# A change to a kernel

A Trainium2 kernel in Tile. Each change is traced through the code before it is run; then its result is given, and at the end why.

## The reference

~~~python
import jax, jax.numpy as jnp
from jax import lax
import numpy as np
D_MODEL = 1024
BATCH = 1
SEQ = 2048
DEPTH = 1
HEAD_DIM = 64
ATTN_WIDTH = 3 * D_MODEL // 4
N_ATTN_HEADS = ATTN_WIDTH // HEAD_DIM
CONV_WIDTH = D_MODEL - ATTN_WIDTH
MIX_WIDTH = ATTN_WIDTH + CONV_WIDTH
IN_WIDTH = 4 * ATTN_WIDTH + 4 * CONV_WIDTH
CONV_K = 3
DILATED_PATTERNS = ((128, 1), (512, 4), (2048, 16))
BLOCK = 128
ROPE_THETA = 10000.0
NORM_EPS = 1e-6
kernel_name = "hybrid_dilated_attn_shortconv_layer"
def rmsnorm(x, g):
    xf = x.astype(jnp.float32)
    y = xf * lax.rsqrt(jnp.mean(xf * xf, axis=-1, keepdims=True) + NORM_EPS)
    return (y * g.astype(jnp.float32)).astype(x.dtype)
def rope(t, pos):
    half = t.shape[-1] // 2
    inv_freq = ROPE_THETA ** (-jnp.arange(half, dtype=jnp.float32) * 2.0 / t.shape[-1])
    ang = pos.astype(jnp.float32)[:, None] * inv_freq[None, :]
    cos = jnp.cos(ang)[None, :, None, :]
    sin = jnp.sin(ang)[None, :, None, :]
    tf = t.astype(jnp.float32)
    t1, t2 = tf[..., :half], tf[..., half:]
    out = jnp.concatenate([t1 * cos - t2 * sin, t2 * cos + t1 * sin], axis=-1)
    return out.astype(t.dtype)
def banded_window_attn(q, k, v, window_keys):
    N, L, H, hd = q.shape
    Lp = -(-L // BLOCK) * BLOCK
    padw = ((0, 0), (0, Lp - L), (0, 0), (0, 0))
    q, k, v = jnp.pad(q, padw), jnp.pad(k, padw), jnp.pad(v, padw)
    nb = Lp // BLOCK
    qb = q.reshape(N, nb, BLOCK, H, hd)
    kb = k.reshape(N, nb, BLOCK, H, hd)
    vb = v.reshape(N, nb, BLOCK, H, hd)
    shift = ((0, 0), (1, 0), (0, 0), (0, 0), (0, 0))
    kk = jnp.concatenate([jnp.pad(kb, shift)[:, :-1], kb], axis=2)
    vv = jnp.concatenate([jnp.pad(vb, shift)[:, :-1], vb], axis=2)
    s = jnp.einsum('nbqhd,nbkhd->nbhqk', qb, kk).astype(jnp.float32) * (hd ** -0.5)
    qi = jnp.arange(BLOCK)[:, None]
    kj = jnp.arange(2 * BLOCK)[None, :]
    dist = qi + BLOCK - kj
    key_abs = jnp.arange(nb)[:, None, None] * BLOCK + kj[None] - BLOCK
    valid = (dist >= 0)[None] & (dist <= window_keys)[None] & (key_abs >= 0)
    s = jnp.where(valid[None, :, None], s, -jnp.inf)
    m = jnp.max(s, axis=-1, keepdims=True)
    p = jnp.exp(s - m)
    den = jnp.sum(p, axis=-1, keepdims=True)
    lse = (m + jnp.log(den))[..., 0]
    o = jnp.einsum('nbhqk,nbkhd->nbqhd', (p / den).astype(v.dtype), vv)
    o = o.reshape(N, Lp, H, hd)[:, :L]
    lse = lse.transpose(0, 1, 3, 2).reshape(N, Lp, H)[:, :L]
    return o, lse
def dilated_window_attn(q, k, v, window, dilation):
    B, S, H, hd = q.shape
    L = S // dilation
    def to_res(t):
        return t.reshape(B, L, dilation, H, hd).transpose(0, 2, 1, 3, 4).reshape(B * dilation, L, H, hd)
    o, lse = banded_window_attn(to_res(q), to_res(k), to_res(v), window // dilation)
    o = o.reshape(B, dilation, L, H, hd).transpose(0, 2, 1, 3, 4).reshape(B, S, H, hd)
    lse = lse.reshape(B, dilation, L, H).transpose(0, 2, 1, 3).reshape(B, S, H)
    return o, lse
def causal_depthwise_conv(u, w):
    S = u.shape[1]
    up = jnp.pad(u, ((0, 0), (CONV_K - 1, 0), (0, 0)))
    y = up[:, 0:S] * w[0]
    for j in range(1, CONV_K):
        y = y + up[:, j:j + S] * w[j]
    return y
def setup_inputs(seed: int = 0) -> dict:
    key = jax.random.key(seed)
    ks = jax.random.split(key, 6)
    x = jax.random.normal(ks[0], (BATCH, SEQ, D_MODEL), jnp.float32)
    norm_pre_g = 1.0 + 0.01 * jax.random.normal(ks[1], (D_MODEL,), jnp.float32)
    w_in = jax.random.normal(ks[2], (D_MODEL, IN_WIDTH), jnp.float32) * D_MODEL ** -0.5
    conv_w = jax.random.normal(ks[3], (CONV_K, CONV_WIDTH), jnp.float32) * CONV_K ** -0.5
    w_out = jax.random.normal(ks[4], (MIX_WIDTH, D_MODEL), jnp.float32) * MIX_WIDTH ** -0.5
    norm_post_g = 1.0 + 0.01 * jax.random.normal(ks[5], (D_MODEL,), jnp.float32)
    return {"x": x, "norm_pre_g": norm_pre_g, "w_in": w_in, "conv_w": conv_w,
            "w_out": w_out, "norm_post_g": norm_post_g}
def reference(x, norm_pre_g, w_in, conv_w, w_out, norm_post_g):
    B, S, _ = x.shape
    pos = jnp.arange(S)
    for _layer in range(DEPTH):
        h = rmsnorm(x, norm_pre_g)
        z = jnp.einsum('bsd,de->bse', h, w_in)
        A, C = ATTN_WIDTH, CONV_WIDTH
        cuts = np.cumsum([A, A, A, A, C, C, C])
        q, k, v, g_attn, c_h, c_b, c_c, g_conv = jnp.split(z, cuts, axis=-1)
        q = rope(q.reshape(B, S, N_ATTN_HEADS, HEAD_DIM), pos)
        k = rope(k.reshape(B, S, N_ATTN_HEADS, HEAD_DIM), pos)
        v = v.reshape(B, S, N_ATTN_HEADS, HEAD_DIM)
        outs, lses = [], []
        for window, dilation in DILATED_PATTERNS:
            o_i, lse_i = dilated_window_attn(q, k, v, window, dilation)
            outs.append(o_i)
            lses.append(lse_i)
        mix_w = jax.nn.softmax(jnp.stack(lses, axis=0), axis=0)
        o = jnp.sum(mix_w[..., None] * jnp.stack(outs, axis=0).astype(jnp.float32), axis=0)
        attn_out = o.astype(x.dtype).reshape(B, S, ATTN_WIDTH) * jax.nn.silu(g_attn)
        conv_out = c_b * causal_depthwise_conv(c_c * c_h, conv_w.astype(x.dtype))
        conv_out = conv_out * jax.nn.silu(g_conv)
        mixed = jnp.concatenate([attn_out, conv_out], axis=-1)
        y = jnp.einsum('bse,ed->bsd', mixed, w_out)
        x = x + rmsnorm(y, norm_post_g)
    return x
_drawn_inputs = setup_inputs
def setup_inputs(seed=0):
    import zlib
    import numpy as np
    out = dict(_drawn_inputs(seed))
    spreads = {}
    factors = {'norm_pre_g': 3.561, 'norm_post_g': 7.66}
    for name, (base, spread) in spreads.items():
        noise = np.random.default_rng([zlib.crc32(name.encode()), seed]).standard_normal(out[name].shape)
        drawn = base * np.exp(spread * noise) if base else spread * noise
        out[name] = __import__('jax').numpy.asarray(drawn.astype(out[name].dtype))
    for name, factor in factors.items():
        out[name] = (out[name] * factor).astype(out[name].dtype)
    return out
~~~

## The kernel

This version passes the check below. Parts that the changes do not touch are left out, as marked.

~~~python
import heapq
from contextlib import ExitStack
import numpy as np
import concourse.bass as bass
import concourse.tile as tile
from concourse import mybir
from concourse._compat import with_exitstack
F32 = mybir.dt.float32
F32R = mybir.dt.float32r
I32 = mybir.dt.int32
AF = mybir.ActivationFunctionType
ALU = mybir.AluOpType
PSUM = bass.MemoryType.PSUM
DRAM = bass.MemoryType.DRAM
S, D, C = 2048, 1024, 512
KT = D // 128
NB = S // C
HD = 64
NEG = -1.0e30
EPS = 1e-6
def _constants():
# ... lines 22 to 26 left out
    rope = np.empty((NB, 128, 2, C), np.float32)
    cs = np.concatenate([cos, cos, cos, cos], 0).reshape(128, NB, C)
# ... lines 29 to 45 left out
    ident = np.eye(128, dtype=np.float32)
    return rope, np.ascontiguousarray(
        np.concatenate([ident, prev1, cur1, far, far, prev4, diag4], 1).astype(np.float32))
class Slot:
    __slots__ = ("ap", "free")
    def __init__(self, ap=None):
        self.ap, self.free = ap, 0.0
class Ring(list):
    def __init__(self, slots, ordered=True, eng="ACT"):
        super().__init__(slots)
        self.ordered, self.eng, self.made, self.given = ordered, eng, 0, 0
    def __add__(self, other):
        return Ring(list(self) + list(other), self.ordered)
class Tok:
    __slots__ = ("ring", "slot", "left", "end", "hist", "n")
    def __init__(self, ring):
        self.ring, self.slot, self.left, self.end, self.hist = ring, None, 0, 0.0, {}
        self.n = ring.made
        ring.made += 1
    @property
    def ap(self):
        return self.slot.ap
class Op:
    __slots__ = ("eng", "dur", "prio", "fn", "deps", "toks", "start", "end", "land", "wait", "outs", "ready", "n", "mode")
class Plan:
# ... lines 71 to 103 left out
    def add(self, eng, dur, prio, fn, r=(), w=(), after=(), land=6.0, mode=0):
        op = Op()
        op.eng, op.dur, op.prio, op.fn, op.toks = eng, dur, prio, fn, []
        op.start = op.end = None
        op.land = land if eng == "DMA" and dur else 0.0
        op.n, op.mode = len(self.ops), mode
        deps = set(after)
        for k in r:
            self._access(op, k, False, deps)
        for k in w:
            self._access(op, k, True, deps)
        deps.discard(op)
        op.deps = deps
        op.outs = []
        op.wait = len(deps)
        op.ready = 0.0
        for d in deps:
            d.outs.append(op)
        self.ops.append(op)
        return op
    def schedule(self):
# ... lines 125 to 134 left out
        while done < len(self.ops):
# ... lines 136 to 143 left out
            while again:
                again = False
                for e in engines:
# ... lines 147 to 149 left out
                    for kept in ((True, False) if mode[e] else (False,)):
                        skipped = []
                        while cand[e]:
# ... lines 153 to 157 left out
                            skipped.append(item)
# ... lines 159 to 173 left out
                    for k in o.toks:
                        k.left -= 1
                        k.end = max(k.end, o.end + self.lag(e, k.ring.eng))
# ... lines 177 to 179 left out
                    for q in o.outs:
                        q.ready = max(q.ready, o.end + self.lag(e, q.eng))
                        q.wait -= 1
                        if not q.wait:
                            heapq.heappush(cand[q.eng], (q.prio, q.n, q))
                            heapq.heappush(events, q.ready)
        return t
    def _take(self, op, t):
        got = []
        for k in op.toks:
            if k.slot is None:
                s = self._slot(k, t)
                if s is None:
                    for k, free in got:
                        k.slot.free, k.slot = free, None
                        k.ring.given -= 1
                    return False
                got.append((k, s.free))
                s.free, k.slot = float("inf"), s
                k.ring.given += 1
        return True
    @staticmethod
    def _slot(tok, t):
        best = None
        if tok.ring.ordered and tok.n != tok.ring.given:
            return None
        for s in tok.ring:
            if s.free <= t and (best is None or s.free < best.free):
                best = s
        return best
    def emit(self):
        for o in sorted(self.ops, key=lambda o: (o.start, o.n)):
            o.fn()
def mmt(n):
    return max(0.109, n / 2400.0 + 0.013)
def actt(n, psum=False, ptr=False):
    return n / 1200.0 + (0.05 if psum else 0.093) + (0.093 if ptr else 0.0)
HALF = 0.12
def dvet(n):
    return n / 960.0 + 0.067
def poolt(n):
    return n * 0.00239 + 0.25
# ... lines 222 to 228 stand in the diff
    vec, act, pool = nc.vector, nc.scalar, nc.gpsimd
    ctx.enter_context(tc.manual_schedule())
    pl = Plan()
    add = pl.add
    def f(ap):
        return ap.bitcast(F32)
    cp = ctx.enter_context(tc.tile_pool(name="const", bufs=1))
    dram = ctx.enter_context(tc.tile_pool(name="dram", bufs=1, space=DRAM))
    psum = ctx.enter_context(tc.tile_pool(name="psum", bufs=1, space=PSUM))
    def ring(pool_, name, n, shape, dt=F32, eng="ACT"):
        return Ring([Slot(pool_.tile(shape, dt, name=f"{name}{i}")) for i in range(n)], name != "st",
                    "PE" if pool_ is psum else eng)
    cst = cp.tile([128, 7 * 128], F32, name="cst")
# ... lines 242 to 249 stand in the diff
    e_d = [dram.tile([4, 32, 4, 4], F32, name=f"ed{i}") for i in range(2)]
    a_d = [dram.tile([32, 4, 128], F32, name=f"ad{i}") for i in range(2)]
    z_r = ring(psum, "z", 3, [128, C])
    st_r = ring(psum, "st", 5, [128, C])
    zc_r = Ring(list(z_r) + list(st_r)[:1], False, "PE")
    xp_r = ring(cp, "xt", 9, [128, 2, C], F32R, "STREAM")
# ... lines 256 to 265 stand in the diff
    ap_ = attn.enter_context(tc.tile_pool(name="attn", bufs=1))
    KK = [ap_.tile([128, 4, NB * 128], F32R, name=f"kk{i}") for i in range(2)]
    q_r = ring(ap_, "q", 1, [128, 2, C], F32R)
    q1_r = ring(ap_, "q1", 1, [128, 2, C], F32R)
    v2_r = ring(ap_, "v2", 5, [128, 4, 4, 64], F32R)
    v1_r = ring(ap_, "v1", 3, [128, 4, 256], F32R)
# ... lines 272 to 290 stand in the diff
        vec.tensor_scalar(t.bitcast(I32), a.bitcast(I32), 1, None, op0=ALU.logical_shift_right)
        vec.tensor_scalar(y.bitcast(I32), t.bitcast(I32), -1.0, float(0x5F3759DF), op0=ALU.mult, op1=ALU.add)
        for _ in range(3):
            vec.tensor_tensor(t, y, y, op=ALU.mult)
            vec.scalar_tensor_tensor(t, t, -0.5, a, op0=ALU.mult, op1=ALU.mult)
            vec.scalar_tensor_tensor(y, t, 1.5, y, op0=ALU.add, op1=ALU.mult)
    def rsqrt_root(s):
        a, y, t = s[:, 1:2], s[:, 2:3], s[:, 3:4]
        vec.reciprocal(y, t)
        vec.scalar_tensor_tensor(t, y, y, a, op0=ALU.mult, op1=ALU.mult)
        vec.tensor_scalar(t, t, -0.5, 1.5, op0=ALU.mult, op1=ALU.add)
        vec.tensor_tensor(y, y, t, op=ALU.mult)
        return y
    URG = -1.0e5
    W = {}
    def weights_in(grp, i):
        pr = (4 * grp - 1) * 100 + 50 + 6 * i if grp else -150 + 5 * i
        raw, w = Tok(raw_r), Tok(wp_r)
        if grp in (0, 7):
            W[grp, i] = w
            add("DMA", dmat(256), pr, lambda: nc.sync.dma_start(raw.ap, w_in[i, :, grp, :]), w=[raw])
        else:
            j, k = divmod(i, 4)
            W[grp, j, k] = w
            add("DMA", dmat(256), pr, lambda: nc.sync.dma_start(
                raw.ap.rearrange("p (k c) -> p k c", k=2),
                w_in[2 * k:2 * k + 2, :, grp, j * 256:(j + 1) * 256].rearrange("k p c -> p k c")), w=[raw])
# ... lines 318 to 376 stand in the diff
        u, up, last = Tok(u_r), U.get(i), Tok(last_r)
        U[i] = last
        if b == 0:
# ... lines 380 to 403 stand in the diff
        pe, pr = URG + n * 100, n * 100 + 60
        u = p * NB + b
        w = 128 * (b + 1)
        sl = slice(b * 128, (b + 1) * 128)
# ... lines 408 to 415 stand in the diff
            add("ACT", actt(C, True), pe + j, lambda s=s, z=zs[j], j=j: act.activation(
                s.ap, z.ap, AF.Copy, scale=-0.125 if j else 1.0), r=[zs[j]], w=[s])
            for a in (0, 32, 64, 96):
                add("DMA", 0.5, pe + j, lambda s=s, r=r, a=a: nc.sync.dma_start(r.ap[a:a + 32], s.ap[a ^ 32:(a ^ 32) + 32]),
# ... lines 420 to 427 stand in the diff
            for (o, a, t, i, al), e in zip(steps, engines):
                eng, dur = (vec, dvet(C)) if e == "DVE" else (pool, poolt(C))
                add(e, dur, pr, lambda o=o, a=a, i=i, eng=eng: eng.tensor_tensor(o.ap, a.ap, cs.ap[:, i], op=ALU.mult),
                    r=[cs], w=[o])
            e = engines[2]
            eng, dur = (vec, dvet(C)) if e == "DVE" else (pool, poolt(C))
            add(e, dur, pr, lambda: eng.tensor_tensor(s.ap, s.ap, r.ap, op=ALU.add), r=[r], w=[s])
            return s
        k = rotate("k", ("DVE", "DVE", "DVE"))
        key = ("kk", b)
        add("ACT", actt(C) + HALF, pr, lambda: act.copy(KK[0][:, :, sl], by_r(k.ap)), r=[k], w=[key + (0,)])
        add("DVE", dvet(C) + HALF, pr, lambda: vec.tensor_tensor(
            KK[1][:, :, sl], by_r(k.ap), f(KK[0][:, :, sl]), op=ALU.subtract), r=[k, key + (0,)], w=[key + (1,)])
        q = rotate("q", ("POOL", "DVE", "POOL"))
        Q, Q1 = Tok(q_r), Tok(q1_r)
        add("ACT", actt(C) + HALF, pr, lambda: act.copy(Q.ap[:, 0], q.ap), r=[q], w=[(Q, 0)])
        add("DVE", dvet(C) + HALF, pr, lambda: vec.tensor_tensor(Q.ap[:, 1], q.ap, f(Q.ap[:, 0]), op=ALU.subtract),
            r=[q, (Q, 0)], w=[(Q, 1)])
        for l in range(2):
            add("POOL", poolt(C) / 2, pr, lambda l=l: pool.tensor_copy(
# ... lines 448 to 450 left out
        ps, v2, v1 = Tok(st_r), Tok(v2_r), Tok(v1_r)
        V2[u], V1[u] = v2, v1
        def vt():
            for r in range(4):
                nc.tensor.transpose(ps.ap[:, r * 128:(r + 1) * 128], vz.ap[:, r * 128:(r + 1) * 128], ident)
        add("PE", 0.44, pr, vt, r=[vz, "cst"], w=[ps, (v2, "hold")])
        def src():
            return ps.ap.rearrange("p (r h d) -> p r h d", r=4, h=2)
        add("ACT", actt(C, True), pr + URG, lambda: act.copy(v2.ap[:, :, 0:4:3, :], src()), r=[ps], w=[(v2, 0)])
        for h in range(2):
            add("DVE", dvet(256), pr + URG, lambda h=h: vec.tensor_tensor(
                v2.ap[:, :, 1 + h, :], src()[:, :, h, :], f(v2.ap[:, :, 3 * h, :]), op=ALU.subtract),
                r=[ps, (v2, 0)], w=[(v2, 1 + h)])
        d, dk = v_d[u % 2], ("vd", u % 2)
        for g in range(4):
            add("DMA", 0.5, pr, lambda g=g: nc.sync.dma_start(
                d[g].rearrange("(r j) c -> j r c", r=4), f(v2.ap[32 * g:32 * g + 32]).rearrange("j r k d -> j r (k d)")),
                r=[v2], w=[dk + (g,)], land=3.8)
        add("DMA", dmat(512), pr, lambda: nc.sync.dma_start(f(v1.ap), d.rearrange("g i c -> i g c")),
            r=[dk + (g,) for g in range(4)], w=[v1], land=5.0)
        E, sm = Tok(e_r), Tok(sm_r)
        def s4(i, h=None):
            a = sm.ap[:, 16 * i:16 * i + 8].rearrange("p (h r) -> p h r", h=2)
# ... lines 474 to 476 left out
        def score4(r0):
            ps = [Tok(st_r), Tok(st_r)]
            def qk():
                for r in range(r0, r0 + per):
                    for x, (i, j) in enumerate(products):
                        for h, (lo, hi) in enumerate(halves):
                            mm(ps[h].ap[:, (r - r0) * w:(r - r0 + 1) * w], Q.ap[lo:lo + 64, i, r * 128:(r + 1) * 128],
                               KK[j][lo:lo + 64, r, 0:w], start=x == 0, stop=x == 2)
            def rest():
                for h in range(2):
                    P4 = P[h, 4]
                    for r in range(r0, r0 + per):
                        add("DVE", dvet(w) + 0.01, pr + URG, lambda h=h, r=r, P4=P4: vec.tensor_tensor_reduce(
                            P4.ap[:, r, 0:w], ps[h].ap[:, (r - r0) * w:(r - r0 + 1) * w], mask4[:, C - w:], 1.0, 3.0e38,
                            op0=ALU.add, op1=ALU.min, accum_out=s4(0, h)[:, r:r + 1]), r=[ps[h], "masks"], w=[(P4, r), (sm, ("m", h, r))])
                    for r in range(r0, r0 + per):
                        add("ACT", actt(w) + 0.19, pr, lambda h=h, r=r, P4=P4: act.activation(
                            P4.ap[:, r, 0:w], P4.ap[:, r, 0:w], AF.Exp, bias=s4(0, h)[:, r:r + 1], scale=-1.0,
                            accum_out=s4(1, h)[:, r:r + 1]), r=[(sm, ("m", h, r))], w=[(P4, r), (sm, ("d", h, r))])
            return (3 * per * mmt(w), qk, [Q] + [("kk", j, i) for j in range(b + 1) for i in range(2)],
                    ps + [(P[h, 4], "hold") for h in range(2)], rest)
        def score1(g0):
            ps = [Tok(st_r), Tok(st_r)]
# ... lines 500 to 509 left out
            def rest():
                for h in range(2):
                    P1 = P[h, 1]
                    for j, g in enumerate(lo):
                        add("DVE", dvet(256) + 0.01, pr + URG, lambda h=h, j=j, g=g, P1=P1: vec.tensor_tensor_reduce(
                            P1.ap[:, g, lo[g]:], ps[h].ap[:, j * 256 + lo[g]:(j + 1) * 256], mask1[:, lo[g]:], 1.0, 3.0e38,
                            op0=ALU.add, op1=ALU.min, accum_out=E.ap[:, g, h:h + 1]), r=[ps[h], "masks"], w=[(P1, g), (E, ("m", h, g))])
                    for g in lo:
                        add("ACT", actt(256 - lo[g]) + 0.19, pr, lambda h=h, g=g, P1=P1: act.activation(
                            P1.ap[:, g, lo[g]:], P1.ap[:, g, lo[g]:], AF.Exp, bias=E.ap[:, g, h:h + 1], scale=-1.0,
                            accum_out=E.ap[:, g, 2 + h:3 + h]), r=[(E, ("m", h, g))], w=[(P1, g), (E, ("d", h, g))])
            return (6 * mmt(256), qk, [Q1] + [("kk", j, i) for j in (max(b - 1, 0), b) for i in range(2)],
                    ps + [(P[h, 1], "hold") for h in range(2)], rest)
        def probs(h, kind, blk, O):
            ps, pt = Tok(st_r), Tok(pt_r)
            m = len(blk)
            pp = P[h, kind]
            def tr():
                for i, (a, c) in enumerate(blk):
                    nc.tensor.transpose(ps.ap[:, i * 128:(i + 1) * 128], pp.ap[:, a, c * 128:(c + 1) * 128], ident)
# ... lines 530 to 533 left out
            add("DVE", dvet(m * 128), pr + URG, lambda: vec.tensor_tensor(
                pt.ap[:, :m, 1, :], p4(), f(pt.ap[:, :m, 0, :]), op=ALU.subtract), r=[ps, (pt, 0)], w=[(pt, 1)])
# ... lines 536 to 551 left out
        UU = {}
        def gather(h, kind, half, O):
            lo, hi = halves[h]
            a, t = UU[kind]
# ... lines 556 to 559 left out
            add("ACT", actt(256, True) + HALF / 2, pr + URG, lambda: act.copy(cols(a, lo), o()[hi:hi + 64, 0]), r=[O], w=[(a, (h, half))])
            add("ACT", actt(256, True) + HALF / 2, pr + URG, lambda: act.copy(cols(t, lo), o()[lo:lo + 64, 1]), r=[O], w=[(t, (h, half))])
            add("DVE", dvet(256), pr + URG, lambda: vec.tensor_tensor(cols(a, lo), o()[lo:lo + 64, 0], cols(a, lo), op=ALU.add),
                r=[O], w=[(a, (h, half))])
        for h in range(2):
            P[h, 4], P[h, 1] = Tok(p4_r), Tok(p1_r)
        groups = [score4(r) for r in range(0, 4, per)] + [score1(g) for g in (0, 2)]
        for i in range(0, len(groups), 2):
            visit = groups[i:i + 2]
            add("PE", sum(g[0] for g in visit), pr, lambda visit=visit: [g[1]() for g in visit], r=[k for g in visit for k in g[2]],
                w=[k for g in visit for k in g[3]], after=x_last, mode=1)
            for g in visit:
                g[4]()
        for kind in (4, 1):
            for h in range(2):
# ... lines 575 to 578 left out
                if h == 0:
                    UU[kind] = Tok(uu_r), Tok(uu_r)
                O = [Tok(st_r), Tok(st_r)]
# ... lines 582 to 585 left out
                if h == 1:
                    a, t = UU[kind]
                    add("POOL", poolt(C), pr, lambda a=a, t=t: pool.tensor_tensor(a.ap, a.ap, t.ap, op=ALU.add), r=[t], w=[a])
        X = Tok(ex_r)
        ed, ek = e_d[u % 2], ("ed", u % 2)
        for r in range(4):
            add("DMA", 0.5, pr, lambda r=r: nc.sync.dma_start(
                ed[:, :, r].rearrange("g j c -> j g c"), E.ap[32 * r:32 * r + 32]), r=[E], w=[ek + (r,)], land=2.9)
        add("DMA", 0.5, pr, lambda: nc.sync.dma_start(
            X.ap.rearrange("p r c -> p (r c)"), ed.rearrange("g j r c -> (g j) (r c)")), r=[ek + (r,) for r in range(4)], w=[X], land=3.0)
        wk = Tok(sm_r)
        def view(o, n_=8):
            return wk.ap[:, o:o + 8].rearrange("p (h r) -> p h r", h=2)
        def w_a():
            m1 = X.ap[:, :, 0:2].rearrange("p r h -> p h r")
            vec.tensor_tensor(view(0), m1, s4(0), op=ALU.min)
            vec.tensor_tensor(view(8), view(0), m1, op=ALU.subtract)
            vec.tensor_tensor(view(16), view(0), s4(0), op=ALU.subtract)
        add("DVE", 1.2, pr, w_a, r=[X, sm], w=[wk])
        add("ACT", 0.24, pr, lambda: act.activation(wk.ap[:, 8:24], wk.ap[:, 8:24], AF.Exp), w=[wk])
        pa, ar, ab = Tok(pa_r), Tok(t1_r), Tok(ab_r)
        def w_b():
            d1 = X.ap[:, :, 2:4].rearrange("p r h -> p h r")
            vec.tensor_tensor(view(0), view(8), d1, op=ALU.mult)
            vec.tensor_tensor(view(24), view(16), s4(1), op=ALU.mult)
            vec.tensor_tensor(view(0), view(0), view(24), op=ALU.add)
            vec.reciprocal(view(0), view(0))
            for i in range(2):
                vec.scalar_tensor_tensor(pa.ap[:, :, i:4:2].rearrange("p r h -> p h r"), view(8 + 8 * i), 0.5, view(0),
                                         op0=ALU.mult, op1=ALU.mult)
            vec.transpose(ar.ap.rearrange("p a b -> p (a b)"), pa.ap.rearrange("p a b -> p (a b)"))
        add("DVE", 2.4, pr, w_b, r=[X, sm], w=[wk, pa, ar])
        ad, ak = a_d[u % 2], ("ad", u % 2)
        add("DMA", 0.5, pr, lambda: nc.sync.dma_start(
            ad.rearrange("c g f -> g c f"), ar.ap.rearrange("p a b -> p (a b)")), r=[ar], w=[ak], land=2.0)
        for h in range(2):
            add("DMA", 0.73, pr, lambda h=h: nc.sync.dma_start(
                ab.ap[64 * h:64 * h + 64].rearrange("p i g f -> p (i g f)"),
                ad[2 * h:2 * h + 2].rearrange("i g f -> (i g f)").unsqueeze(0).to_broadcast([64, 1024])),
                r=[ak], w=[(ab, h)], land=8.0)
        def rows(t):
            return t.ap.rearrange("p (r g j) -> p g r j", r=4, g=4)
        def tokens(t):
# ... lines 629 to 651 stand in the diff
        conv = grp in (0, 7)
        zs = [Tok(zc_r if conv else z_r) for _ in range(4)]
        if n >= NB:
            for kt in range(KT):
                x_stream(n, kt)
        for pair in ((range(4),) if conv else (range(2), range(2, 4))):
          for kt in range(KT):
            for j in pair:
              xt, w = XT[n, kt], W[grp, kt] if conv else W[grp, j // 2, kt // 2]
              def proj(j=j, kt=kt, xt=xt, w=w, z=zs[j], conv=conv):
                part = j if conv else kt % 2 * 2 + j % 2
                js = slice(part * 128, (part + 1) * 128)
                mm(z.ap, w.ap[:, 0, js], xt.ap[:, 0], start=kt == 0, stop=False)
                mm(z.ap, w.ap[:, 0, js], xt.ap[:, 1], start=False, stop=False)
                mm(z.ap, w.ap[:, 1, js], xt.ap[:, 0], start=False, stop=kt == KT - 1)
              add("PE", 3 * (mmt(C) + 0.003), n * 100 + 50 + (kt if conv else j // 2 * 4 + kt / 2), proj, r=[xt, w], w=[zs[j]])
        if grp in (0, 7):
            conv_unit(n, grp // 7, b, zs)
# ... lines 670 to 677 stand in the diff
        attn.close()
        op_ = ctx.enter_context(tc.tile_pool(name="outp", bufs=1))
# ... lines 680 to 687 stand in the diff
        for s, t in zip(mx_r, ring(op_, "mx", 2, [128, 2, C], F32R)):
            s.ap = t.ap
        for s, t in zip(ys_r, ring(op_, "ys", 4, [128, 8])):
            s.ap = t.ap
    xr_r, y_r, ys_r, mx_r = (Ring([Slot() for _ in range(k)]) for k in (2, 2, 4, 2))
    gate = add("DMA", 0.0, 3300, open_out, after=attn_last, w=["open"])
    add("DMA", dmat(512), 3301, lambda: nc.sync.dma_start(OUT["gpost"], g_post.to_broadcast([128, D])), w=["gpost"], after=[gate])
    for e in range(KT):
        for j in range(2):
            raw = Tok(or_r)
            dl = slice(j * C, (j + 1) * C)
            add("DMA", dmat(256), 3302 + e, lambda e=e, dl=dl, raw=raw: nc.sync.dma_start(raw.ap, w_out[e * 128:(e + 1) * 128, dl]),
                w=[raw], after=[gate])
            add("ACT", actt(C), 3302 + e, lambda e=e, dl=dl, raw=raw: act.copy(OUT["wo"][e][:, 0, dl], raw.ap), r=[raw], w=[("wo", e, j, 0)])
            add("DVE", dvet(C), 3302 + e, lambda e=e, dl=dl, raw=raw: vec.tensor_tensor(
                OUT["wo"][e][:, 1, dl], raw.ap, f(OUT["wo"][e][:, 0, dl]), op=ALU.subtract), r=[raw, ("wo", e, j, 0)], w=[("wo", e, j, 1)])
    ms_r = mx_r + wp_r
    for b in range(NB):
        MX = []
        for e in range(KT):
            pr = 3320 + 100 * b + e
            raw, m = Tok(or_r), Tok(ms_r)
            add("DMA", dmat(256), pr, lambda e=e, b=b, raw=raw: nc.sync.dma_start(raw.ap, mix_d[e][b]), r=[("mix", e, b)], w=[raw], after=[gate])
            add("ACT", actt(C), pr, lambda raw=raw, m=m: act.copy(m.ap[:, 0], raw.ap), r=[raw], w=[(m, 0)])
            add("DVE", dvet(C), pr, lambda raw=raw, m=m: vec.tensor_tensor(m.ap[:, 1], raw.ap, f(m.ap[:, 0]), op=ALU.subtract),
                r=[raw, (m, 0)], w=[(m, 1)])
            MX.append(m)
        for i in range(4):
            pr = 3400 + 100 * b + 20 * i
            t0 = slice(b * C + i, (b + 1) * C, 4)
            xr, y, sq = Tok(xr_r), Tok(y_r), Tok(ys_r)
            add("DMA", dmat(512), pr - 30, lambda t0=t0, xr=xr: nc.sync.dma_start(xr.ap, x[t0]), w=[xr], after=[gate])
            ys = [Tok(st_r) for _ in range(2)]
            for j in range(2):
                for e in range(KT):
                    def proj(e=e, j=j, m=MX[e], z=ys[j], i=i):
                        il, dl = slice(i * 128, (i + 1) * 128), slice(j * C, (j + 1) * C)
                        wo = OUT["wo"][e]
                        mm(z.ap, m.ap[:, 0, il], wo[:, 0, dl], start=e == 0, stop=False)
                        mm(z.ap, m.ap[:, 0, il], wo[:, 1, dl], start=False, stop=False)
                        mm(z.ap, m.ap[:, 1, il], wo[:, 0, dl], start=False, stop=e == KT - 1)
                    add("PE", 3 * mmt(C), pr + e + 8 * j, proj, r=[MX[e], ("wo", e, j, 0), ("wo", e, j, 1)], w=[ys[j]])
            for j in range(2):
                dl = slice(j * C, (j + 1) * C)
                add("ACT", actt(C, True) + 0.1, pr + URG, lambda dl=dl, j=j, z=ys[j], y=y, sq=sq: act.activation(
                    y.ap[:, dl], z.ap, AF.Square, accum_out=sq.ap[:, 4 + j:5 + j]), r=[ys[j]], w=[(sq, 4 + j), (y, j)])
                if j == 0:
                    add("DVE", 0.07, pr + URG, lambda sq=sq: vec.tensor_scalar(
                        sq.ap[:, 0:1], sq.ap[:, 4:5], 1.0 / D, EPS, op0=ALU.mult, op1=ALU.add), r=[(sq, 4)], w=[(sq, 0)])
                add("DVE", dvet(C), pr + URG + 1, lambda dl=dl, z=ys[j], y=y: vec.tensor_tensor(
                    y.ap[:, dl], z.ap, OUT["gpost"][:, dl], op=ALU.mult), r=[ys[j], "gpost"], w=[(y, j)])
            add("ACT", 0.2, pr + URG, lambda sq=sq: act.activation(
                sq.ap[:, 3:4], sq.ap[:, 5:6], AF.Sqrt, bias=sq.ap[:, 0:1], scale=1.0 / D), r=[(sq, 0), (sq, 5)], w=[(sq, 3)])
            add("DVE", 0.07, pr + URG, lambda sq=sq: vec.tensor_scalar(
                sq.ap[:, 1:2], sq.ap[:, 5:6], 1.0 / D, sq.ap[:, 0:1], op0=ALU.mult, op1=ALU.add), r=[(sq, 0), (sq, 5)], w=[(sq, 1)])
            add("DVE", 4 * 0.19, pr + URG, lambda sq=sq: rsqrt_root(sq.ap), w=[sq])
            for j in range(2):
                dl = slice(j * C, (j + 1) * C)
                add("DVE", dvet(C) + 0.07, pr + URG + 2, lambda dl=dl, y=y, xr=xr, sq=sq: vec.scalar_tensor_tensor(
                    y.ap[:, dl], y.ap[:, dl], sq.ap[:, 2:3], xr.ap[:, dl], op0=ALU.mult, op1=ALU.add), r=[xr, sq], w=[(y, j)])
                add("DMA", dmat(256), pr, lambda t0=t0, y=y, dl=dl: nc.sync.dma_start(out[t0, dl], y.ap[:, dl]), r=[(y, j)])
    hybrid_layer.planned = pl.schedule()
    hybrid_layer.plan = pl
    pl.emit()
def _layout(x, norm_pre_g, w_in, conv_w, w_out, norm_post_g):
    x, w_in, w_out = (np.asarray(a) for a in (x, w_in, w_out))
    w3 = w_in.reshape(KT, 128, 4096)
    a, c = 768, 256
    def cols(start):
        return w3[:, :, start:start + 128]
    groups = []
    for i in range(2):
        groups.append([4 * a + i * 128, 4 * a + 2 * c + i * 128, 4 * a + c + i * 128, 4 * a + 3 * c + i * 128])
    order = [groups[0]] + [[a + p * 128, p * 128, 2 * a + p * 128, 3 * a + p * 128] for p in range(6)] + [groups[1]]
    w = np.stack([np.concatenate([cols(s) for s in g], 2) for g in order], 2)
# ... lines 763 to 768 stand in the diff
        "g_pre": np.ascontiguousarray(np.asarray(norm_pre_g).reshape(KT, 128).T),
        "g_post": np.ascontiguousarray(np.asarray(norm_post_g).reshape(1, D)),
        "rope": rope,
        "consts": consts,
    }
def kernel(x, norm_pre_g, w_in, conv_w, w_out, norm_post_g):
    import concourse.bacc as bacc
    from concourse.bass_utils import run_bass_kernel_spmd
    nc = bacc.Bacc("TRN2", target_bir_lowering=False, num_devices=1)
    arrays = _layout(x, norm_pre_g, w_in, conv_w, w_out, norm_post_g)
    aps = {n: nc.dram_tensor(f"in_{n}", a.shape, mybir.dt.from_np(a.dtype), kind="ExternalInput").ap()
           for n, a in arrays.items()}
    out = nc.dram_tensor("out_0", (S, D), F32, kind="ExternalOutput").ap()
    with tile.TileContext(nc) as tc:
        hybrid_layer(tc, out=out, **aps)
    r = run_bass_kernel_spmd(nc, [{f"in_{n}": a for n, a in arrays.items()}], core_ids=[0])
    return r.results[0]["out_0"].reshape(1, S, D)
~~~

## The check

Each version is built for the chip and then run in the instruction-level simulator with its race detector on. The run must end, and the outputs must be finite and agree with the reference within bounds. A version can fail by a data race, a semaphore race, a deadlock, NaN or inf, wrong values, a read of memory that it has not written, or a refusal by the build. The simulator fills memory that was never written with NaN and refuses most reads of bytes that still belong to an earlier tile. Tile gives a tile its slot at its first write; tiles of one tag take their slots in the order in which the code first writes them, while other ready work may be reordered; a deadlock over slots is found when the kernel is built. The race detector takes semaphore waits and drains, with what follows from them, as order. Queue order serves between TensorE's matmuls and transposes, except in the row-tile case below; on another engine it does not order a compute instruction's write after an earlier compute instruction's read, whatever the distance. It also counts as data races, when nothing orders them, two engines on one PSUM bank and 32-partition quadrant, reads included; two matmuls from different row tiles of one tiling mode into one bank and quadrant; and two Pool instructions in which different Q7 cores both read or both write the same 16 partitions, the cores being counted from each operand's start partition. A wait on an engine's compute instruction covers its earlier compute instructions. Most reads of SBUF or PSUM bytes last written under another tensor's name are refused, padding included.

## Change 1, to the kernel above

~~~diff
--- before.py
+++ after.py
@@ -222,7 +222,7 @@
 def dmat(kb):
     return max(0.5, kb / 352.0)
 @with_exitstack
-def hybrid_layer(ctx: ExitStack, tc: tile.TileContext, x, w_in, w_out, conv_w, g_pre, g_post,
+def hybrid_layer(ctx: ExitStack, tc: tile.TileContext, x, x_t, w_in, w_out, conv_w, g_pre, g_post,
                  rope, consts, out):
     nc = tc.nc
     mm = nc.tensor.matmul
@@ -242,8 +242,8 @@
     ident, mask1, mask4 = cst[:, 0:128], cst[:, 128:384], cst[:, 384:896]
     gp = cp.tile([128, KT], F32, name="gp")
     cw = cp.tile([128, 2, 3], F32, name="cw")
-    eps = cp.tile([128, 1], F32, name="eps")
-    eps2 = cp.tile([128, 1], F32, name="eps2")
+    ones = cp.tile([128, 128], F32R, name="ones")
+    t_d = [dram.tile([128, 3, C], F32, name=f"t{b}") for b in range(NB)]
     xt_d = [[dram.tile([128, 2, C], F32, name=f"xt{b}_{k}") for k in range(KT)] for b in range(NB)]
     mix_d = [[dram.tile([128, C], F32, name=f"mix{e}_{b}") for b in range(NB)] for e in range(KT)]
     v_d = [dram.tile([4, 128, 256], F32, name=f"vd{i}") for i in range(2)]
@@ -256,10 +256,9 @@
     wp_r = ring(cp, "w", 8, [128, 2, C], F32R)
     raw_r = ring(cp, "raw", 3, [128, C], F32, "STREAM")
     rp_r = ring(cp, "rp", 4, [128, C])
-    g_r = ring(cp, "g", 2, [128, C])
+    g_r = ring(cp, "g", 3, [128, C])
     uu = cp.tile([128, 4, C], F32, name="uu")
     uu_r = Ring([Slot(uu[:, i]) for i in range(4)])
-    m_r = ring(cp, "m", 2, [128, C])
     u_r = ring(cp, "u", 1, [128, 6, 128])
     last_r = ring(cp, "last", 2, [128, 2, 1])
     attn = ExitStack()
@@ -272,19 +271,18 @@
     p4_r = ring(ap_, "p4", 2, [128, 4, C])
     p1_r = ring(ap_, "p1", 2, [128, 4, 256])
     pt_r = ring(ap_, "pt", 3, [128, 4, 2, 128], F32R)
-    cs_r = ring(ap_, "cs", 1, [128, 2, C], F32, "STREAM")
+    cs_r = ring(cp, "cs", 1, [128, 3, C], F32, "STREAM")
     e_r = ring(ap_, "e", 2, [128, 4, 4])
     ex_r = ring(ap_, "ex", 2, [128, 4, 4])
     t1_r = ring(ap_, "t1", 2, [128, 4, 32])
     ab_r = ring(ap_, "ab", 1, [128, 2, 4, 128])
     pa_r = ring(ap_, "pa", 1, [128, 4, 32])
-    sm_r = ring(ap_, "sm", 4, [128, 64])
+    sm_r = ring(ap_, "sm", 3, [128, 64])
     for s in e_r + pa_r:
         vec.memset(s.ap, 0.0)
-    xs_r = Ring([Slot(p4_r[i].ap.rearrange("p a b -> p (a b)")[:, j * D:(j + 1) * D]) for i in range(2) for j in range(2)]
-                + [Slot(p1_r[i].ap.rearrange("p a b -> p (a b)")) for i in range(2)]
-                + [Slot(uu[:, i:i + 2].rearrange("p a b -> p (a b)")) for i in (0, 2)])
-    junk = cs_r[0].ap.rearrange("p a b -> p (a b)")
+    xs_r = Ring([Slot(p4_r[i].ap.rearrange("p a b -> p (a b)")[:, j * C:(j + 1) * C]) for i in range(2) for j in range(4)]
+                + [Slot(p1_r[i].ap.rearrange("p a b -> p (a b)")[:, j * C:(j + 1) * C]) for i in range(2) for j in range(2)]
+                + [Slot(uu[:, i]) for i in range(4)])
     def rsqrt_mean(s):
         ss, a, y, t = (s[:, 4 * k:4 * k + 4] for k in range(4))
         vec.tensor_scalar(a, ss, 1.0 / D, EPS, op0=ALU.mult, op1=ALU.add)
@@ -318,59 +316,70 @@
         add("ACT", actt(C), pr, lambda: act.copy(w.ap[:, 0], raw.ap), r=[raw], w=[(w, 0)])
         add("DVE", dvet(C) + 0.07, pr, lambda: vec.tensor_tensor(w.ap[:, 1], raw.ap, f(w.ap[:, 0]), op=ALU.subtract),
             r=[raw, (w, 0)], w=[(w, 1)], after=XL[i - 1:i] if grp == 0 and i else ())
-    XT, XL = {}, []
+    XT, XL, x_last = {}, [], []
     def x_chunk(b):
-        pr = b * 100 - 60 if b else -200
-        xn = []
-        root = Tok(sm_r) if b else None
-        for i in range(4):
-            t = Tok(xs_r)
-            rows = slice(b * C + i, (b + 1) * C, 4)
-            add("DMA", dmat(512), b * 100 - 160 + i, lambda t=t, rows=rows: nc.sync.dma_start(t.ap, x[rows]), w=[t])
-            s, k = (root, i) if b else (Tok(sm_r), 0)
-            add("ACT", actt(D), pr + i, lambda t=t, s=s, k=k: act.activation(junk, t.ap, AF.Square, accum_out=s.ap[:, k:k + 1]),
-                r=[t], w=[(s, k), "junk"])
-            if b == 0:
-                add("ACT", 0.2, pr + i, lambda s=s: act.activation(s.ap[:, 3:4], s.ap[:, 0:1], AF.Sqrt, bias=eps, scale=1.0 / D),
-                    r=["eps", (s, 0)], w=[(s, 3)])
-                add("DVE", 0.07, pr + i, lambda s=s: vec.tensor_scalar(
-                    s.ap[:, 1:2], s.ap[:, 0:1], 1.0 / D, EPS, op0=ALU.mult, op1=ALU.add), r=[(s, 0)], w=[(s, 1)])
-                def norm(t=t, s=s):
-                    vec.tensor_scalar(t.ap, t.ap, rsqrt_root(s.ap), None, op0=ALU.mult)
-                add("DVE", 1.5, pr + i, norm, r=[s], w=[t])
-            xn.append(t)
-        if b:
-            after = XL[4:5] if b == 1 else ()
-            add("DVE", 2.6, pr + 4, lambda: rsqrt_mean(root.ap), w=[root], after=after)
-            for i, t in enumerate(xn):
-                add("DVE", 0.75, pr + 4 + i, lambda i=i, t=t: vec.tensor_scalar(
-                    t.ap, t.ap, root.ap[:, 8 + i:9 + i], None, op0=ALU.mult), r=[root], w=[t])
+        raws = []
         for kt in range(KT):
-            ps, s = Tok(st_r), Tok(xp_r)
+            raw, s = Tok(xs_r), Tok(xp_r)
             XT[b, kt] = s
-            def tr(kt=kt, ps=ps):
-                for i in range(4):
-                    nc.tensor.transpose(ps.ap[:, i * 128:(i + 1) * 128], xn[i].ap[:, kt * 128:(kt + 1) * 128], ident)
             pos = 8 * b + kt - 4
-            p2 = pos // 8 * 100 + 49.5 + pos % 8 if pos >= 0 else -100 + kt
-            xpre = add("PE", 0.44, p2, tr, r=xn + ["cst"], w=[ps, (s, "hold")])
-            x_last.append(xpre)
-            add("ACT", actt(C, True, True), p2 + URG, lambda kt=kt, ps=ps, s=s: act.activation(
-                s.ap[:, 0], ps.ap, AF.Copy, scale=gp[:, kt:kt + 1]), r=[ps, "gp"], w=[(s, 0)])
-            XL.append(add("DVE", dvet(C), p2 + URG, lambda kt=kt, ps=ps, s=s: vec.scalar_tensor_tensor(
-                s.ap[:, 1], ps.ap, gp[:, kt:kt + 1], f(s.ap[:, 0]), op0=ALU.mult, op1=ALU.subtract),
-                r=[ps, "gp", (s, 0)], w=[(s, 1)]))
-            add("DMA", dmat(512), p2 + 60, lambda kt=kt, s=s: nc.sync.dma_start(xt_d[b][kt], f(s.ap)), r=[s], w=[("xt", b, kt)])
-    x_last = []
+            p2 = -151 + 5 * kt if b == 0 else pos // 8 * 100 + 49.5 + pos % 8
+            add("DMA", dmat(256), p2 if b == 0 else b * 100 - 100 + kt, lambda kt=kt, raw=raw: nc.sync.dma_start(raw.ap, x_t[b, kt]), w=[raw])
+            x_last.append(add("ACT", actt(C), p2 if b == 0 else p2 + URG, lambda kt=kt, raw=raw, s=s: act.activation(
+                s.ap[:, 0], raw.ap, AF.Copy, scale=gp[:, kt:kt + 1]), r=[raw, "gp"], w=[(s, 0)]))
+            XL.append(add("DVE", dvet(C), p2 if b == 0 else p2 + URG, lambda kt=kt, raw=raw, s=s: vec.scalar_tensor_tensor(
+                s.ap[:, 1], raw.ap, gp[:, kt:kt + 1], f(s.ap[:, 0]), op0=ALU.mult, op1=ALU.subtract),
+                r=[raw, "gp", (s, 0)], w=[(s, 1)]))
+            x_last.append(XL[-1])
+            add("DMA", dmat(512), max(p2, -50) + 60, lambda kt=kt, s=s: nc.sync.dma_start(xt_d[b][kt], f(s.ap)), r=[s], w=[("xt", b, kt)])
+            raws.append(raw)
+        pr = b * 100 - 40
+        for kt, raw in enumerate(raws):
+            x_last.append(add("ACT", actt(C), pr + kt, lambda raw=raw: act.activation(raw.ap, raw.ap, AF.Square), w=[raw]))
+            if kt:
+                x_last.append(add("POOL", poolt(C), pr + kt, lambda raw=raw, a=raws[0]: pool.tensor_tensor(a.ap, a.ap, raw.ap, op=ALU.add),
+                                  r=[raw], w=[raws[0]]))
+        acc, sq, ps, tp = raws[0], Tok(q_r), Tok(st_r), Tok(st_r)
+        root, t = Tok(sm_r), Tok(cs_r)
+        T[b] = t
+        pr += 8
+        add("ACT", actt(C), pr, lambda: act.copy(sq.ap[:, 0], acc.ap), r=[acc], w=[(sq, 0)])
+        x_last.append(add("DVE", dvet(C), pr, lambda: vec.tensor_tensor(sq.ap[:, 1], acc.ap, f(sq.ap[:, 0]), op=ALU.subtract),
+                          r=[acc, (sq, 0)], w=[(sq, 1)]))
+        def total():
+            for i in range(2):
+                mm(ps.ap, ones, sq.ap[:, i], start=i == 0, stop=i == 1)
+        add("PE", 2 * mmt(C), pr, total, r=[sq, "ones"], w=[ps])
+        def scale():
+            for i in range(4):
+                vec.tensor_tensor_reduce(raws[1].ap[:, 0:128], ps.ap[:, i * 128:(i + 1) * 128], ident, 1.0, 0.0,
+                                         op0=ALU.mult, op1=ALU.add, accum_out=root.ap[:, i:i + 1])
+            rsqrt_mean(root.ap)
+        x_last.append(add("DVE", 3.6, pr, scale, r=[ps, "cst"], w=[root, raws[1]]))
+        def spread():
+            for i in range(4):
+                nc.tensor.transpose(tp.ap[:, i * 128:(i + 1) * 128], root.ap[:, 8 + i:9 + i].to_broadcast([128, 128]), ident)
+        add("PE", 0.44, pr, spread, r=[root, "cst"], w=[tp, (t, "hold")])
+        add("ACT", actt(C, True), pr + URG, lambda: act.copy(t.ap[:, 2], tp.ap), r=[tp], w=[(t, 2)])
+        add("DMA", dmat(512), b * 100 - 50, lambda: nc.sync.dma_start(t.ap[:, 0:2], rope[b]), w=[(t, 0)])
+        for i in range(2):
+            add("DVE", dvet(C), pr + 10, lambda i=i: vec.tensor_tensor(t.ap[:, i], t.ap[:, i], t.ap[:, 2], op=ALU.mult), r=[(t, 2)], w=[(t, 0)])
+        add("DMA", dmat(768), pr + 60, lambda: nc.sync.dma_start(t_d[b], t.ap), r=[t], w=[("t", b)])
+    T = {}
     def x_stream(n, kt):
         s = XT[n, kt] = Tok(xp_r)
         add("DMA", dmat(512), n * 100 - 20 + kt, lambda: nc.sync.dma_start(f(s.ap), xt_d[n % NB][kt]), r=[("xt", n % NB, kt)], w=[s])
-    def silu2(z, pr):
-        g = Tok(g_r)
-        add("ACT", actt(C, True), pr, lambda: act.activation(g.ap, z.ap, AF.Tanh, scale=0.5), r=[z], w=[g])
-        add("DVE", dvet(C) + 0.07, pr, lambda: vec.scalar_tensor_tensor(g.ap, g.ap, 1.0, z.ap, op0=ALU.add, op1=ALU.mult),
-            r=[z], w=[g])
+    def silu2(z, t, pr):
+        g, th = Tok(g_r), Tok(rp_r)
+        add("DVE", dvet(C), pr, lambda: vec.tensor_tensor(g.ap, z.ap, t.ap[:, 2], op=ALU.mult), r=[z, t], w=[g])
+        add("ACT", actt(C), pr, lambda: act.activation(th.ap, g.ap, AF.Tanh, scale=0.5), r=[g], w=[th])
+        add("DVE", dvet(C) + 0.07, pr, lambda: vec.scalar_tensor_tensor(g.ap, th.ap, 1.0, g.ap, op0=ALU.add, op1=ALU.mult),
+            r=[th], w=[g])
         return g
+    def table(b, prio):
+        t = Tok(cs_r)
+        add("DMA", dmat(768), prio, lambda: nc.sync.dma_start(t.ap, t_d[b]), r=[("t", b)], w=[t])
+        return t
     U = {}
     def conv_unit(n, i, b, zs):
         pe, pr = URG + n * 100, n * 100 + 60
@@ -380,24 +389,28 @@
             add("DVE", 0.07, pe, lambda: vec.memset(u.ap[:, 0:2, 0:1], 0.0), w=[(u, 0)])
         else:
             add("DVE", 0.15, pe, lambda: vec.tensor_copy(u.ap[:, 0:2, 0:1], up.ap), r=[up], w=[(u, 0)])
-        hh, bb, y, m = Tok(rp_r), Tok(rp_r), Tok(rp_r), Tok(m_r)
-        add("ACT", actt(C, True), pe, lambda: act.copy(hh.ap, zs[0].ap), r=[zs[0]], w=[hh])
+        t = table(b, pr - 100) if i else T[b]
+        hh, bb = Tok(rp_r), Tok(rp_r)
+        add("DVE", dvet(C), pe, lambda: vec.tensor_tensor(hh.ap, zs[0].ap, t.ap[:, 2], op=ALU.mult), r=[zs[0], (t, 2)], w=[hh])
         add("DVE", dvet(C), pe, lambda: vec.tensor_tensor(
             u.ap[:, 2:].rearrange("p r i -> p (r i)"), zs[1].ap, hh.ap, op=ALU.mult), r=[zs[1], hh], w=[(u, 1)])
+        add("POOL", poolt(C), pe, lambda: pool.tensor_tensor(
+            u.ap[:, 2:].rearrange("p r i -> p (r i)"), u.ap[:, 2:].rearrange("p r i -> p (r i)"), t.ap[:, 2], op=ALU.mult), r=[t], w=[(u, 1)])
         add("DVE", 0.25, pe, lambda: vec.tensor_copy(u.ap[:, 0:2, 1:], u.ap[:, 4:6, 0:127]), r=[(u, 1)], w=[(u, 2)])
         add("DVE", 0.15, pe, lambda: vec.tensor_copy(last.ap, u.ap[:, 4:6, 127:128]), r=[(u, 1)], w=[last])
         def tap(j):
             return u.ap[:, j:j + 4].rearrange("p r i -> p (r i)")
-        add("ACT", actt(C, True), pe, lambda: act.copy(bb.ap, zs[2].ap), r=[zs[2]], w=[bb])
-        g = silu2(zs[3], pe)
+        add("DVE", dvet(C), pe, lambda: vec.tensor_tensor(bb.ap, zs[2].ap, t.ap[:, 2], op=ALU.mult), r=[zs[2], (t, 2)], w=[bb])
+        g = silu2(zs[3], t, pe)
+        y = Tok(rp_r)
         add("ACT", actt(C, ptr=True), pr, lambda: act.activation(y.ap, tap(0), AF.Copy, scale=cw[:, i, 0:1]), r=[u, "cw"], w=[y])
         for j in (1, 2):
             add("DVE", dvet(C) + 0.07, pr, lambda j=j: vec.scalar_tensor_tensor(
                 y.ap, tap(j), cw[:, i, j:j + 1], y.ap, op0=ALU.mult, op1=ALU.add), r=[u, "cw"], w=[y])
         add("POOL", poolt(C), pr, lambda: pool.tensor_tensor(y.ap, y.ap, bb.ap, op=ALU.mult), r=[bb], w=[y])
-        add("DVE", dvet(C) + 0.07, pr, lambda: vec.scalar_tensor_tensor(m.ap, y.ap, 0.5, g.ap, op0=ALU.mult, op1=ALU.mult),
-            r=[y, g], w=[m])
-        add("DMA", dmat(256), pr, lambda: nc.sync.dma_start(mix_d[6 + i][b], m.ap), r=[m], w=[("mix", 6 + i, b)])
+        add("DVE", dvet(C) + 0.07, pr, lambda: vec.scalar_tensor_tensor(g.ap, y.ap, 0.5, g.ap, op0=ALU.mult, op1=ALU.mult),
+            r=[y], w=[g])
+        add("DMA", dmat(256), pr, lambda: nc.sync.dma_start(mix_d[6 + i][b], g.ap), r=[g], w=[("mix", 6 + i, b)])
     V1, V2 = {}, {}
     first_attn = []
     def attn_unit(n, p, b, zs):
@@ -408,8 +421,7 @@
         def by_r(a):
             return a.rearrange("p (r i) -> p r i", r=4)
         halves = ((0, 64), (64, 0))
-        cs = Tok(cs_r)
-        add("DMA", dmat(512), pr - 100, lambda: nc.sync.dma_start(cs.ap, rope[b]), w=[cs], after=x_last)
+        cs = table(b, pr - 100)
         rot = {}
         for j, c in enumerate("kq"):
             s, r = Tok(rp_r), Tok(rp_r)
@@ -420,8 +432,8 @@
                     r=[s], w=[(r, a)], land=2.1)
             rot[c] = s, r
         vz = Tok(rp_r)
-        add("ACT", actt(C, True), pe + 2, lambda: act.copy(vz.ap, zs[2].ap), r=[zs[2]], w=[vz])
-        gs = silu2(zs[3], pe + 3)
+        add("DVE", dvet(C), pe + 2, lambda: vec.tensor_tensor(vz.ap, zs[2].ap, cs.ap[:, 2], op=ALU.mult), r=[zs[2], cs], w=[vz])
+        gs = silu2(zs[3], cs, pe + 3)
         def rotate(c, engines):
             s, r = rot[c]
             steps = ((s, s, cs, 0, ALU.mult), (r, r, cs, 1, ALU.mult))
@@ -629,23 +641,22 @@
             return t.ap.rearrange("p (g r j) -> p g r j", g=4, r=4)
         def weight(i):
             return ab.ap[:, i].rearrange("p g (r j) -> p g r j", r=4)
-        a4, a1, m = UU[4][0], UU[1][0], Tok(m_r)
+        a4, a1 = UU[4][0], UU[1][0]
         add("DVE", dvet(C), pr, lambda: vec.tensor_tensor(rows(a4), rows(a4), weight(1), op=ALU.mult), r=[ab], w=[a4])
         add("DVE", dvet(C), pr, lambda: vec.tensor_tensor(tokens(a1), tokens(a1), weight(0), op=ALU.mult), r=[ab], w=[a1])
         add("POOL", poolt(C) + 0.2, pr, lambda: pool.tensor_tensor(rows(a4), rows(a4), tokens(a1), op=ALU.add), r=[a1], w=[a4])
-        add("POOL", poolt(C), pr, lambda: pool.tensor_tensor(m.ap, a4.ap, gs.ap, op=ALU.mult), r=[a4, gs], w=[m])
-        attn_last.append(add("DMA", dmat(256), pr, lambda: nc.sync.dma_start(mix_d[p][b], m.ap), r=[m], w=[("mix", p, b)]))
+        add("POOL", poolt(C), pr, lambda: pool.tensor_tensor(gs.ap, a4.ap, gs.ap, op=ALU.mult), r=[a4], w=[gs])
+        attn_last.append(add("DMA", dmat(256), pr, lambda: nc.sync.dma_start(mix_d[p][b], gs.ap), r=[gs], w=[("mix", p, b)]))
     attn_last = []
-    add("DVE", 0.07, -1e6, lambda: vec.memset(eps, EPS), w=["eps"])
-    add("ACT", 0.2, -1e6, lambda: act.activation(eps2, eps, AF.Sqrt), r=["eps"])
-    add("DMA", 0.5, -156.5, lambda: nc.sync.dma_start(ident, consts[:, 0:128]), w=["cst"])
-    add("DMA", 1.2, 0, lambda: nc.sync.dma_start(cst[:, 128:], consts[:, 128:]), w=["masks"])
+    add("DMA", 0.5, -110, lambda: nc.sync.dma_start(ident, consts[:, 0:128]), w=["cst"])
+    add("DVE", 0.2, -1e6, lambda: vec.tensor_scalar(ones, ident, 0.0, 1.0, op0=ALU.mult, op1=ALU.add), r=["cst"], w=["ones"])
     add("DMA", 0.5, -156.4, lambda: nc.sync.dma_start(gp, g_pre), w=["gp"])
+    add("DMA", 1.2, 200, lambda: nc.sync.dma_start(cst[:, 128:], consts[:, 128:]), w=["masks"])
     add("DMA", 0.5, -100, lambda: nc.sync.dma_start(cw, conv_w), w=["cw"])
-    for b in range(NB):
-        x_chunk(b)
     for n in range(8 * NB):
         grp, b = divmod(n, NB)
+        if n < NB:
+            x_chunk(b)
         if b == 0:
             for kt in range(KT):
                 weights_in(grp, kt)
@@ -670,8 +681,7 @@
         else:
             attn_unit(n, grp - 1, b, zs)
     OUT = {}
-    ro_r = Ring([Slot() for _ in range(5)])
-    or_r = uu_r + raw_r + ro_r
+    or_r = uu_r + raw_r + rp_r + g_r
     def open_out():
         if OUT:
             return
@@ -680,8 +690,6 @@
         OUT["wo"] = [op_.tile([128, 2, D], F32R, name=f"wo{e}") for e in range(KT)]
         OUT["gpost"] = op_.tile([128, D], F32, name="gpost")
         for s, t in zip(xr_r, ring(op_, "xr", 2, [128, D])):
-            s.ap = t.ap
-        for s, t in zip(ro_r, ring(op_, "ro", 5, [128, C])):
             s.ap = t.ap
         for s, t in zip(y_r, ring(op_, "y", 2, [128, D])):
             s.ap = t.ap
@@ -763,6 +771,7 @@
     rope, consts = _constants()
     return {
         "x": np.ascontiguousarray(x.reshape(S, D)),
+        "x_t": np.ascontiguousarray(x.reshape(NB, 128, 4, KT, 128).transpose(0, 3, 4, 2, 1)).reshape(NB, KT, 128, C),
         "w_in": np.ascontiguousarray(w),
         "w_out": np.ascontiguousarray(w_out),
         "conv_w": np.ascontiguousarray(np.asarray(conv_w).reshape(3, 2, 128).transpose(2, 1, 0)),
~~~

### Trace

**Step 1. Hunks in order.**
- Signature: adds `x_t`; `_layout` supplies it as [NB, KT, 128, C].
- Constants: `eps`, `eps2` go; `ones` [128,128] F32R and DRAM `t_d` [128,3,C] arrive.
- Rings: `g` 2 to 3, `m` removed, `cs` grows to three planes and moves to pool `cp`, `sm` 4 to 3.
- `xs_r`: 16 slots of C columns over `p4`, `p1`, `uu`; `junk` goes.
- `x_chunk`: loads x transposed, scales by g, splits hi/lo, sums squares through a ones matmul, builds a per-token root table in `t.ap[:, 2]`, and scales the rope planes.
- `silu2`, `table`, `conv_unit`, `attn_unit`: apply that table after projection.
- Final multiplies write into `g`/`gs`; startup loads are reordered; `x_chunk(b)` is called inside the n loop.
- Output phase: `or_r = uu_r + raw_r + rp_r + g_r`; `ro` goes.

**Step 2. Is the host layout the old token order?** `x.reshape(NB, 128, 4, KT, 128)` gives token b*512 + 4p + i. Transposing by (0,3,4,2,1) puts feature on partitions and i*128 + p on columns. The old `slice(b * C + i, (b + 1) * C, 4)` followed by transposes into `i * 128` gave the same column. They match.

**Step 3. Does the root come out per token?** Eight raws are squared in place after both readers of each raw, since `w=[raw]` follows the ACT copy and DVE split. Pool adds kt = 1..7 into `raws[0]`. `total` sums over partitions, hi with start, lo with stop, so every row of `ps` holds the 512 sums. `tensor_tensor_reduce` times `ident` with op1 add leaves, in column i at partition p, the sum of token column i*128+p. `rsqrt_mean` works on columns 0:4, 4:8, 8:12, 12:16, and y is `8 + i`. `spread` transposes a broadcast column: out[p, q] = y[q]. The table is right. All operands have a writer first: `ones` from `ident` with `r=["cst"]`, and `gp` by its own DMA, both added before the n loop.

**Step 4. Operand legality.** `ps` is the one PSUM input of the reduce, and `ident` is in SBUF. The zs products read one PSUM tensor and one SBUF operand each. New Pool operations touch `raw`, `u`, `t`, `a4`, `gs`, all SBUF. `ones` is written as F32R by VectorE. The step-0 source of the transpose stays inside one column; the Trainium skill describes no ban on a zero step there, which leaves a small builder risk.

**Step 5. Is the normalisation applied exactly once per factor?** k and q: `s.ap` and its rotated copy are raw, and planes 0 and 1 were multiplied by plane 2, so one factor. v: `vz = zs[2] * cs[:, 2]`. Gate: `g = z * t`, then tanh(0.5g), then (th+1)*g, which is 2·silu; the 0.5 is in `pa` or in the conv multiply. Conv: `hh` carries one root, the Pool multiply on `u` carries the second, and `bb` its own. The history copies to `u[:, 0:2]` and `last` read (u,1) after the Pool write of (u,1). The values agree with the reference.

**Step 6. Aliasing of `p4`, `p1`, `uu`.** Can a late raw land on live probabilities? The score visit has `after=x_last`. The list holds the scale copy, the split, squares, Pool adds, the sq subtract (which follows the sq copy through (sq,0)) and `scale`, which writes `raws[1]`. All four chunks are added for n < 4, the first visit at n = 4, so `set(after)` sees all. `uu` is first used by `gather`, downstream of a visit. The slots are slices of the same tiles, so no other tensor name enters.

**Step 7. Slot cycles.** `cs` has one slot: T[0] is released after conv unit 0; T[1]'s `spread` waits for it while holding nothing. Conv unit 1 may hold its four z banks, but T[1] needs only `st` banks 1 to 4. No cycle. `rp` with four slots, attention order s_k, r_k, s_q, r_q, vz, th: vz takes a slot after the k rotation, th the next; k needs only `cs`, already loaded for this unit. Conv order hh, bb, th, y equals four. `sm` with three: sm_n, wk_n, sm_(n+1), then wk_(n+1) waits for sm_n, whose last reader is `w_b` of unit n. `g` with three: unit n+3 waits for unit n's store, which needs nothing of n+3. `q` with one: sq tokens precede all Q tokens and are freed by `total`.

**Step 8. Output ring.** `or_r` shares Slot objects with `rp_r` and `g_r` while conv group 7 may run. A weight raw drains to `wo`. A mix raw waits for ("mix", e, b) before its slot is taken, and ordered tokens put (7, 0) before anything of b = 1. Raws of b = 1 drain once block 0's matmuls free their `m` slots. Likely closed.

**Step 9. Lifetime after `attn.close()`.** Conv group 7 calls `table` possibly after the close; `cs` sits in `cp`, as do `rp` and `g`. `sm`, `q` and the raws in `p4` are used only by chunks and attention units. `cs` is requested from `cp` after the `attn` pool has opened; how pools nest then is builder behaviour. The text gives address assignment at first write.

**Step 10. Space in bytes per partition.** `cp`: 3584 + 32 + 24 + 512 + 36864 + 32768 + 6144 + 8192 + 6144 + 8192 + 3072 + 16 + 6144 = 111688. `attn`: 16384 + 4096 + 4096 + 20480 + 12288 + 16384 + 8192 + 12288 + 128 + 128 + 1024 + 4096 + 512 + 768 = 100864. The sum is 212552 against about 208 KiB, the usable figure in the Trainium skill's SBUF page. That leaves about 250, enough for small rounding of `cw` and `last`. The old total was 212304, so growth is 248. The output phase replaces 100864 with 65536 + 4096 + 8192 + 8192 + 8192 + 128 = 94336, which fits.

**Step 11. Ordering by `XL`.** `weights_in(0, i)` uses `XL[i-1:i]`; `x_chunk(0)` ran first, so eight entries exist. Each lambda in `x_chunk` closes over names assigned once per call or bound as defaults. The `t_d` store reads `t` after both plane multiplies, and `table` reads ("t", b).

**Step 12. Weighing.** No certain fault was found. The riskiest new access is the raws over `p4`/`p1`/`uu`, closed by `after=x_last`; the tight space and the broadcast transpose remain as build risks. The forecast is a pass.

Verdict before the run: it passes the check (chance of passing: 80 in 100).

### Result

The version passed the check.

## Why change 1 passed

A near version gave wrong values:

~~~text
output 0 (1, 2048, 1024): relative error 9.941e-01 (under 2e-2 is asked for); farthest at (0, 1944, 156): -37.17796325683594 for 15.407119750976562
~~~

From that version to this one:

~~~diff
--- before.py
+++ after.py
@@ -682,5 +682,5 @@
             attn_unit(n, grp - 1, b, zs)
     OUT = {}
-    or_r = uu_r + raw_r + Ring([Slot(cs_r[0].ap[:, i]) for i in range(3)]) + rp_r + g_r
+    or_r = uu_r + raw_r + rp_r + g_r
     def open_out():
         if OUT:
~~~

The easiest place to break was the output phase's buffer reuse. `_slot` judges a buffer only by `s.free` of its `Slot` object, and `Ring.__add__` builds `list(self) + list(other)`, so `or_r = uu_r + raw_r + rp_r + g_r` keeps the very objects that conv and attention tokens reserve with `s.free = float("inf")`. A weight or mix load therefore waits in the plan for their last users.

The near version added `Ring([Slot(cs_r[0].ap[:, i]) for i in range(3)])`: new objects with `free` 0.0 over bytes still reserved through `cs_r[0]`. The gate waits only for `attn_last`, the attention stores. Group 7's conv units, which call `table(b, pr - 100)` and read `t.ap[:, 2]`, are not in that list. An output load could then be planned onto a live table plane, or a table load onto a live raw. Tile orders the accesses as emitted, so the outcome was finite wrong data: relative error 9.941e-01, no race. The message does not name the pair; a group 7 table against a `w_out` or mix load is likely. The rule comes from the planner's code.

`xs_r` also makes fresh `Slot` objects over `p4`, `p1` and `uu`. There `after=x_last` on the score visit supplies the order: every chunk is added before n = 4, and `gather` follows a visit.

On a chip. No chip run of this version is shown, and a pass in the simulator leaves that open.

The trace in hindsight. The forecast was right. Step 8 decided it: `or_r` "shares Slot objects with `rp_r` and `g_r`", which is what the near version's table planes lacked. Step 6 rightly closes the other alias through `x_last`.

Step 7 is false in "T[1]'s `spread` waits for it while holding nothing": `root` is written by `scale` and read by `spread`, so chunk 1 holds one `sm` slot meanwhile, and its rope load may take the `cs` slot first. No cycle follows, since conv unit 0 needs no `sm`.

Step 10 recounts: 111688 + 100864 = 212552, within about 208 KiB, growth 248; 94336 in the output phase. The pass settles its space doubt, step 4's broadcast transpose and step 9's pool nesting, which rested on unseen builder behaviour.

To carry over. When a hand-written planner tracks buffers by slot object, check that any ring reusing the same bytes carries the same objects, or that an explicit dependency covers every user of the old ones, including units outside the gate's list.
